# A change to a kernel

A Trainium2 kernel in Tile for eight cores. Each change is traced through the code before it is run; then its result is given, and at the end why.

## The inputs

From the reference program:

~~~python
D_MODEL = 1024
BATCH = 1
SEQ = 256
DEPTH = 2
N_ATTN = (DEPTH + 1) // 2
N_LRU = DEPTH // 2
N_DENSE = (DEPTH + 1) // 2
N_MOE = DEPTH // 2
N_HEADS = 8
HEAD_DIM = D_MODEL // N_HEADS // 2
V_DIM = 2 * HEAD_DIM
Q_BLOCK = 128
SCALE = HEAD_DIM ** -0.5
NEG_INF = -1e30
NUM_BUCKETS = 32
MAX_EXACT = NUM_BUCKETS // 2
MAX_DISTANCE = 128
D_RNN = 1280
N_LRU_BLOCKS = 10
LRU_BLOCK = D_RNN // N_LRU_BLOCKS
CONV_WIDTH = 4
LRU_C = 8.0
D_FF = 2816
N_EXPERTS = 8
TOP_K = 2
D_FF_EXPERT = 3584
NORM_EPS = 1e-6
SUBLN_EPS = 1e-5
kernel_name = "hybrid_diffattn_rglru_moe"
~~~

The reference program's inputs, by name, type and shape, before any split over the cores:

~~~text
x: bfloat16 [1, 256, 1024]
norm_mix: bfloat16 [2, 1024]
norm_ffn: bfloat16 [2, 1024]
norm_final: bfloat16 [1024]
rel_bias: bfloat16 [32, 8]
attn_w_qkv: bfloat16 [1, 1024, 3072]
attn_w_o: bfloat16 [1, 1024, 1024]
attn_lambda_q1: bfloat16 [1, 64]
attn_lambda_k1: bfloat16 [1, 64]
attn_lambda_q2: bfloat16 [1, 64]
attn_lambda_k2: bfloat16 [1, 64]
attn_subln: bfloat16 [1, 128]
lru_w_in: bfloat16 [1, 1024, 2560]
lru_conv_w: bfloat16 [1, 4, 1280]
lru_conv_b: bfloat16 [1, 1280]
lru_gate_a_w: bfloat16 [1, 10, 128, 128]
lru_gate_a_b: bfloat16 [1, 1280]
lru_gate_x_w: bfloat16 [1, 10, 128, 128]
lru_gate_x_b: bfloat16 [1, 1280]
lru_lambda: bfloat16 [1, 1280]
lru_w_out: bfloat16 [1, 1280, 1024]
ffn_w_gate: bfloat16 [1, 1024, 2816]
ffn_w_up: bfloat16 [1, 1024, 2816]
ffn_w_down: bfloat16 [1, 2816, 1024]
moe_router: bfloat16 [1, 1024, 8]
moe_w_gate: bfloat16 [1, 8, 1024, 3584]
moe_w_up: bfloat16 [1, 8, 1024, 3584]
moe_w_down: bfloat16 [1, 8, 3584, 1024]
~~~

## The kernel

This version passes the check below. Parts that the changes do not touch are left out, as marked.

~~~python
import math
import ml_dtypes
import numpy as np
import concourse.bass as bass
from concourse import mybir
f32 = mybir.dt.float32
f16 = mybir.dt.float16
bf = mybir.dt.bfloat16
i32 = mybir.dt.int32
u32 = mybir.dt.uint32
AF = mybir.ActivationFunctionType
ALU = mybir.AluOpType
AX = mybir.AxisListType
ET = mybir.EngineType
# ... lines 15 to 18 left out
AG = "R p f -> S p R f"
# ... lines 20 to 46 left out
    with tc.collective(replica_groups=ALL, shared_outs=[e for e, _ in pairs], sems=len(pairs)) as cc:
        sems = cc.sems
        incs = [cc.remote_dma_broadcast_einops(e, m, remote_sem=s, repeat=AG) for (e, m), s in zip(pairs, sems)]
        for (e, _), s, i in zip(pairs, sems, incs):
            cc.wait_inc(s, i, acquire=[e])
def _alltoall(tc, pairs):
    with tc.collective(replica_groups=ALL, shared_outs=[e for e, _ in pairs], sems=len(pairs)) as cc:
        sems = cc.sems
        incs = [cc.remote_dma_broadcast_einops(e, m, remote_sem=s, rearrange="R p S f -> S p R f") for (e, m), s in zip(pairs, sems)]
# ... lines 56 to 62 stand in the diff
    S, V, A, T, G = nc.sync, nc.vector, nc.scalar, nc.tensor, nc.gpsimd
    out = outs[0]
    def stt(o, i0, sc, i1, op0, op1, **k):
        return V.scalar_tensor_tensor(out=o, in0=i0, scalar=sc, in1=i1, op0=op0, op1=op1, **k)
    def dump(pool, ap, n):
        ob = pool.tile([128, n], bf, name="ob")
        V.tensor_copy(ob[:], ap)
        S.dma_start(out=out[0:128, 0:n], in_=ob[:])
    NT = [4 if l % 2 == 0 else 3 for l in range(8)]
# ... lines 72 to 74 left out
    def bulk(o, i, gate=None):
        d = S.dma_start(out=o, in_=i)
        if gate is not None:
            tc.add_manual_dep(d.ins, gate.ins.name, DEP, reason="behind an exchange")
        if len(issued) >= DEPTH:
            tc.add_manual_dep(d.ins, issued[-DEPTH].ins.name, DEP, reason="shallow queue")
# ... lines 81 to 85 left out
    def load_expert(pool, l):
        e = par_s + l if l % 2 == 0 else l - par_s
        st = par_s * 3 if l % 2 == 0 else par_s * 4
# ... lines 89 to 93 left out
        for w, nm in ((wgm, "moe_w_gate"), (wum, "moe_w_up")):
            src = ins[nm][0, bass.ds(e, 1), :, bass.ds(st * 128, n)].rearrange("e (k p) f -> p (e k) f", p=128)
            for q in range(2):
                pending.append((w[l][:, 4 * q:4 * q + 4, :], src[:, 4 * q:4 * q + 4, :]))
        src = ins["moe_w_down"][0, bass.ds(e, 1), bass.ds(st * 128, n), :].rearrange("e (k p) f -> p (e k) f", p=128)
# ... lines 99 to 101 left out
    with tc.sbuf_pool(name="keep", bufs=1) as keep, tc.psum_pool(name="jp", bufs=1) as jp:
        wz = keep.tile([128, 512], bf, name="wz")
        V.memset(wz[:], 0.0)
        jk = jp.tile([128, 512], f32, name="jk")
        def warm(n):
            for _ in range(n):
                T.matmul(jk[:], lhsT=wz[:, 0:128], rhs=wz[:], start=True, stop=True)
        NEARLY = 5
        with tc.sbuf_pool(name="pre", bufs=1) as pre:
            idf = keep.tile([128, 128], f32, name="idf")
            G.memset(idf[:], 1.0)
            G.affine_select(out=idf[:], in_=idf[:], pattern=[[-1, 128]], compare_op=ALU.is_equal, fill=0.0, base=0, channel_multiplier=1)
            rbv = pre.tile([33, 1], bf, name="rbv")
# ... lines 115 to 117 left out
            oneb = keep.tile([128, 128], bf, name="oneb")
            V.memset(oneb[:], 1.0)
            n05 = keep.tile([128, 2], f32, name="n05")
            V.memset(n05[:], -0.5)
            idb = keep.tile([128, 128], bf, name="idb")
            V.tensor_copy(idb[:], idf[:])
            idh = keep.tile([128, 128], f16, name="idh")
# ... lines 125 to 136 left out
            xd = ins["x"]
# ... lines 138 to 143 left out
            own = pid * 128
            ch0 = (pid % 5) * 256
            blk0 = (pid % 5) * 2
            par_s = pid % 2
            wqkv = pre.tile([128, 8, 3, 128], bf, name="wqkv")
            wq_d = ins["attn_w_qkv"][0].rearrange("(k p) (t f) -> p k t f", p=128, t=3)
            for t in range(3):
                (S, A, S)[t].dma_start(out=wqkv[:, :, t, :], in_=wq_d[:, :, t, bass.ds(own, 128)])
            rows = pre.tile([20, 128], bf, name="rows")
            xo = pre.tile([128, 2, 128], bf, name="xo")
            lam4 = pre.tile([1, 4, 64], bf, name="lam4")
            for i, nm in enumerate(["attn_lambda_q1", "attn_lambda_k1", "attn_lambda_q2", "attn_lambda_k2"]):
                G.dma_start(out=lam4[:, i, :], in_=ins[nm][:, :])
            G.dma_start(out=rows[3:4, :], in_=ins["attn_subln"][:, :])
            G.dma_start(out=rows[0:1, :], in_=ins["norm_mix"][1:2, bass.ds(own, 128)])
            G.dma_start(out=rows[1:3, :], in_=ins["norm_ffn"][:, :])
            cols0 = pre.tile([128, 8], f32, name="cols0")
            cols = keep.tile([128, 20], f32, name="cols")
            x1T = pre.tile([128, 256], f32, name="x1T")
            x2T = pre.tile([128, 256], f32, name="x2T")
            oT_all = pre.tile([128, 8, 256], f16, name="oT_all", tag="xa")
            xall_f = pre.tile([128, 8, 256], f16, name="xall_f", tag="xb")
            sall_f = pre.tile([128, 8, 2], f32, name="sall_f")
            sall_l = pre.tile([128, 8, 2], f32, name="sall_l")
            dgc = pre.tile([128, 2, 4, 128], f16, name="dgc")
            xpad = pre.tile([128, 2, 260], f16, name="xpad")
            norm_at = {}
            def finish_norm(pool, sall, tag):
                s2 = pool.tile([128, 2], f32, name="s2_" + tag)
                norm_at[tag] = V.tensor_reduce(out=s2[:], in_=sall.rearrange("p r h -> p h r"), axis=AX.X, op=ALU.add)
                V.tensor_scalar(out=s2[:], in0=s2[:], scalar1=1.0 / 1024, scalar2=1e-6, op0=ALU.mult, op1=ALU.add)
                r = pool.tile([128, 2], f32, name="r_" + tag)
                G.tensor_tensor(out=r[:], in0=s2[:], in1=n05[:], op=ALU.pow)
                return r
            def spread(pool, ps, r, tag):
                d = pool.tile([128, 2, 128], f32, name="d_" + tag)
                for h in range(2):
                    V.tensor_scalar_mul(d[:, h, :], idf[:], r[:, h:h + 1])
                for h in range(2):
                    T.matmul(ps[:, h * 128:(h + 1) * 128], lhsT=onef[:], rhs=d[:, h, :], start=True, stop=True)
            tl = keep.tile([128, 2], f32, name="tl")
            def preload(func):
                A.activation(tl[:, 0:1], onef[:, 0:1], func)
            def sumsq(pool, ps, xT, tag):
                sq = pool.tile([128, 256], bf, name="sq_" + tag)
                A.activation(sq[:], xT, AF.Square)
                for h in range(2):
                    T.matmul(ps[:, h:h + 1], lhsT=sq[:, h * 128:h * 128 + 128], rhs=oneb[:, 0:1], start=True, stop=True)
                st = pool.tile([128, 2], f32, name="st_" + tag)
                norm_at["st_" + tag] = V.tensor_copy(st[:], ps[:, 0:2])
                return st
            with tc.psum_pool(name="ps0", bufs=1) as ps0, tc.sbuf_pool(name="at", bufs=1) as at:
                warm(5)
                gp = ps0.tile([1, 384], f32, name="gp", tag="m")
                T.matmul(gp[:], lhsT=rbv[:], rhs=oh[:], start=True, stop=True)
                gb = at.tile([1, 384], bf, name="gb")
                V.tensor_copy(gb[:], gp[:])
                bias = at.tile([128, 384], bf, name="bias")
# ... lines 202 to 212 stand in the diff
                wo = pre.tile([128, 8, 128], bf, name="wo")
                bulk(wo[:], ins["attn_w_o"][0].rearrange("(k p) f -> p k f", p=128))
                wgu = [keep.tile([128, 8, 384], bf, name="wgu%d" % j, tag=("wgm5", "wum5")[j]) for j in range(2)]
                for j, nm in enumerate(("ffn_w_gate", "ffn_w_up")):
                    for q in range(2):
                        bulk(wgu[j][:, 4 * q:4 * q + 4, 0:352], ins[nm][0].rearrange("(k p) f -> p k f", p=128)[:, 4 * q:4 * q + 4, :])
                wd = keep.tile([128, 3, 1024], bf, name="wd", tag="wdm5")
                bulk(wd[:, 0:2, :], ins["ffn_w_down"][0, 0:256, :].rearrange("(t p) f -> p t f", p=128))
                bulk(wd[0:96, 2, :], ins["ffn_w_down"][0, 256:352, :])
                win = pre.tile([128, 8, 4, 128], bf, name="win")
                win_d = ins["lru_w_in"][0].rearrange("(k p) f -> p k f", p=128)
                bulk(win[:, :, 2:4, :], win_d[:, :, bass.ds(ch0 + 1280, 256)].rearrange("p k (b f) -> p k b f", f=128))
                bulk(win[:, :, 0:2, :], win_d[:, :, bass.ds(ch0, 256)].rearrange("p k (b f) -> p k b f", f=128))
                gxw = pre.tile([128, 2, 2, 128], bf, name="gxw")
                bulk(gxw[:, :, 0, :], ins["lru_gate_a_w"][0, bass.ds(blk0, 2)].rearrange("b p f -> p b f"))
                bulk(gxw[:, :, 1, :], ins["lru_gate_x_w"][0, bass.ds(blk0, 2)].rearrange("b p f -> p b f"))
                wout = pre.tile([128, 10, 128], bf, name="wout")
                bulk(wout[:], ins["lru_w_out"][0].rearrange("(k p) f -> p k f", p=128))
                gf1 = keep.tile([128, 128], bf, name="gf1")
                S.dma_start(out=gf1[:], in_=ins["norm_ffn"][1:2, :].to_broadcast([128, 128]))
                gfo = keep.tile([128, 128], bf, name="gfo")
                S.dma_start(out=gfo[:], in_=ins["norm_final"][:].unsqueeze(0).to_broadcast([128, 128]))
                S.dma_start(out=par, in_=pti[bass.ds(par_s, 1), :].to_broadcast([128, 1]))
                rt = pre.tile([128, 8], bf, name="rt")
                S.dma_start(out=rt[:], in_=ins["moe_router"][0])
                for l in range(NEARLY):
                    load_expert(keep, l)
                ss = at.tile([128, 2], f32, name="ss")
                junk = at.tile([128, 2, 1024], bf, name="junk")
                pc = ps0.tile([128, 8], bf, name="pc", tag="m")
                T.transpose(pc[:], rows0[:], idb[0:8, 0:8])
                V.tensor_copy(cols0[:], pc[:])
                stt(junk[:, 0, :], x_sb[:, 0, :], 1.0, x_sb[:, 0, :], ALU.mult, ALU.mult, accum_out=ss[:, 0:1])
                A.activation(junk[:, 1, :], x_sb[:, 1, :], AF.Square, accum_out=ss[:, 1:2])
                xT_ps = [ps0.tile([128, 4, 256], bf, name="xT_ps%d" % i) for i in range(2)]
                xgT = at.tile([128, 8, 256], f16, name="xgT")
                warm(2)
                for h in range(2):
                    for k in range(8):
                        T.transpose(xT_ps[k // 4][:, k % 4, h * 128:(h + 1) * 128], x_sb[:, h, k * 128:(k + 1) * 128], idb[:])
                t0 = at.tile([128, 2], f32, name="t0")
# ... lines 254 to 259 stand in the diff
                    else:
                        V.tensor_scalar_mul(xgT[:, k, :], xT_ps[k // 4][:, k % 4, :], cols0[:, k:k + 1])
                q_ps = [ps0.tile([128, 256], f32, name="q_ps%d" % t) for t in range(2)]
                qT = at.tile([128, 2, 256], f16, name="qT")
                for k in range(8):
# ... lines 265 to 352 stand in the diff
                for h in range(2):
                    T.transpose(xo_ps[:, h * 128:(h + 1) * 128], xo[:, h, :], idb[:])
                warm(10)
                xoT = at.tile([128, 256], f32, name="xoT")
                V.tensor_copy(xoT[:], xo_ps[:])
                xoTg = at.tile([128, 256], f32, name="xoTg")
                V.tensor_scalar_mul(xoTg[:], xoT[:], cols[:, 1:2])
                spl = pre.tile([128, 2], f32, name="spl")
                t2 = pre.tile([128, 2], f32, name="t2")
                stt(t2[:], cols[:, 8:10], -1.0, cols[:, 8:10], ALU.mult, ALU.max)
                A.activation(t2[:], t2[:], AF.Exp, scale=-1.0)
                A.activation(t2[:], t2[:], AF.Ln, bias=1.0)
                V.tensor_scalar(out=spl[:], in0=cols[:, 8:10], scalar1=-1.0, scalar2=0.0, op0=ALU.mult, op1=ALU.max)
                for b_ in range(2):
                    for j in range(4):
                        V.tensor_scalar_mul(dgc[:, b_, j, :], idh[:], cols[:, 12 + 4 * b_ + j:13 + 4 * b_ + j])
# ... lines 369 to 376 stand in the diff
                stt(xg1[:], x1_ps[:], cols[:, 1:2], xoTg[:], ALU.mult, ALU.add)
                V.tensor_tensor(out=x1T[:], in0=x1_ps[:], in1=xoT[:], op=ALU.add)
                if tap == "x1T":
                    return dump(at, x1T[:], 256)
                sp_ps = ps0.tile([128, 2], f32, name="sp_ps", tag="m")
                st1 = sumsq(pre, sp_ps, x1T[:], "f")
                pump(8, norm_at["st_f"])
                preload(AF.Silu)
                _gather(tc, [(xall_f[:], xg1[:]), (sall_f[:], st1[:])])
                warm(10)
                V.tensor_tensor(out=spl[:], in0=spl[:], in1=t2[:], op=ALU.add)
                sp4 = pre.tile([128, 2], f32, name="sp4")
                nsp4 = pre.tile([128, 2], f32, name="nsp4")
                V.tensor_scalar_mul(sp4[:], spl[:], 4.0)
                V.tensor_scalar_mul(nsp4[:], spl[:], -4.0)
                x1Tg = pre.tile([128, 256], f32, name="x1Tg")
                V.tensor_scalar_mul(x1Tg[:], x1T[:], cols[:, 0:1])
            with tc.psum_pool(name="ps1", bufs=1, reuse_waits="tile") as ps1, tc.sbuf_pool(name="ff", bufs=1, reuse_waits="tile") as ff:
# ... lines 395 to 397 left out
                aT_f = ff.tile([128, 3, 256], f16, name="aT_f")
                dT = ff.tile([128, 8, 256], f16, name="dT")
# ... lines 400 to 407 left out
                def act_f(t):
                    w = HW[t]
                    tg, tu, sg = [ff.tile([128, 256], f32, name="%s%d" % (nm, t)) for nm in ("tg", "tu", "sgf")]
                    V.tensor_tensor(out=tg[0:w], in0=gu_f[t][0:w, 0, :], in1=rfs[0:w], op=ALU.mult)
                    A.activation(sg[0:w], tg[0:w], AF.Silu)
# ... lines 413 to 420 left out
                spread(ff, rf, r1, "f")
# ... lines 422 to 425 left out
                down_f(0)
                up_f(2)
                act_f(2)
                down_f(1)
                warm(2)
                down_f(2)
                for i in range(4):
                    dT_at = (A.copy if i % 2 else V.tensor_copy)(dT[:, 2 * i:2 * i + 2, :], dn[i][:])
                dall = pre.tile([128, 8, 256], f16, name="dall", tag="xc")
# ... lines 435 to 441 stand in the diff
                xg2 = pre.tile([128, 256], f16, name="xg2")
                stt(xg2[:], x2_ps[:], cols[:, 0:1], x1Tg[:], ALU.mult, ALU.add)
                V.tensor_tensor(out=x2T[:], in0=x2_ps[:], in1=x1T[:], op=ALU.add)
                if tap == "x2T":
                    return dump(ff, x2T[:], 256)
                sp2_ps = ps1.tile([128, 2], f32, name="sp2_ps", tag="gu_f1")
                st2 = sumsq(pre, sp2_ps, x2T[:], "l")
                pump(8, norm_at["st_l"])
                preload(AF.Exp)
                xall_l = pre.tile([128, 8, 256], f16, name="xall_l", tag="xa")
                _gather(tc, [(xall_l[:], xg2[:]), (sall_l[:], st2[:])])
# ... lines 453 to 455 left out
                x2o = keep.tile([128, 2, 128], f32, name="x2o")
                V.tensor_copy(x2o[:], x2o_ps[:])
                warm(9)
            with tc.psum_pool(name="ps2", bufs=1, reuse_waits="tile") as ps2, tc.sbuf_pool(name="lr", bufs=1, reuse_waits="tile") as lr:
                def t22(nm, dt=f32):
                    return lr.tile([128, 2, 256], dt, name=nm)
                y, xc = t22("y", f16), t22("xc", f16)
                ta, ti, av, a2, tz, hs, gg, g2 = [t22(n) for n in ("ta", "ti", "av", "a2", "tz", "hs", "gg", "g2")]
                yall = [pre.tile([128, 8, 256], f16, name="yall%d" % b, tag=("xb", "xc")[b]) for b in range(2)]
                rb = ps2.tile([128, 256], f32, name="rb")
                rbs = lr.tile([128, 256], f32, name="rbs")
                xb_ps = [ps2.tile([128, 256], f32, name="xb_ps%d" % i) for i in range(2)]
                gt_ps = [ps2.tile([128, 256], f32, name="gt_ps%d" % i) for i in range(2)]
# ... lines 469 to 511 stand in the diff
                V.tensor_tensor(out=a2[:, 1, :], in0=a2[:, 1, :], in1=ti[:, 1, :], op=ALU.mult)
                for b_ in range(2):
                    V.tensor_tensor_scan(out=hs[:, b_, :], data0=av[:, b_, :], data1=a2[:, b_, :], initial=0.0, op0=ALU.mult, op1=ALU.add)
                    y_at = stt(y[:, b_, :], hs[:, b_, :], 0.5, gg[:, b_, :], ALU.mult, ALU.mult)
                if tap == "y":
                    return dump(lr, y[:].rearrange("p a f -> p (a f)"), 512)
                _gather(tc, [(yall[b_][:], y[:, b_, :]) for b_ in range(2)])
                pump(3, y_at)
                warm(26)
                x3T_ps = ps2.tile([128, 256], f32, name="x3T_ps", tag="xb_ps0")
                x3_ps = ps2.tile([128, 2, 128], f32, name="x3_ps", tag="cv_ps0")
                for b_ in range(2):
                    for R in range(5):
                        T.matmul(x3T_ps[:], lhsT=wout[:, 2 * R + b_, :], rhs=yall[b_][:, R, :], start=b_ + R == 0, stop=b_ == 1 and R == 4)
                    for h in range(2):
                        for R in range(5):
                            T.matmul(x3_ps[:, h, :], lhsT=yall[b_][:, R, h * 128:h * 128 + 128], rhs=wout[:, 2 * R + b_, :],
                                     start=b_ + h + R == 0, stop=b_ + h == 2 and R == 4)
                x3T = lr.tile([128, 256], f32, name="x3T")
                V.tensor_tensor(out=x3T[:], in0=x3T_ps[:], in1=x2T[:], op=ALU.add)
# ... lines 532 to 543 stand in the diff
                if tap == "x3":
                    return dump(lr, x3o[:].rearrange("p a f -> p (a f)"), 256)
# ... lines 546 to 552 stand in the diff
            sgs = [mo.tile([128, 256], bf, name="sg%d" % i) for i in range(2)]
            ybs = [mo.tile([128, 8, 256], f16, name="yb%d" % i) for i in range(2)]
# ... lines 555 to 575 stand in the diff
            M = mo.tile([128, 2, 8], bf, name="M")
            for h in range(2):
                V.max(out=m8[:, h, :], in_=lg[:, h, :])
            for h in range(2):
                V.max_index(out=i8[:, h, :], in_max=m8[:, h, :], in_values=lg[:, h, :])
            i8f = mo.tile([128, 2, 2], f32, name="i8f")
            V.tensor_copy(i8f[:], i8[:, :, 0:2])
            V.tensor_tensor(out=oh2[:], in0=iof[:].unsqueeze(1).unsqueeze(1).to_broadcast([128, 2, 2, 8]),
                            in1=i8f[:].unsqueeze(3).to_broadcast([128, 2, 2, 8]), op=ALU.is_equal)
            V.tensor_tensor(out=M[:], in0=oh2[:, :, 0, :], in1=oh2[:, :, 1, :], op=ALU.add)
            pos_ps = ps3.tile([128, 3, 8], f32, name="pos_ps", tag="dp0")
            T.matmul(pos_ps[:, 0, :], lhsT=tri[:], rhs=M[:, 0, :], start=True, stop=True)
            T.matmul(pos_ps[:, 1, :], lhsT=oneb[:], rhs=M[:, 0, :], start=True, stop=False)
            T.matmul(pos_ps[:, 1, :], lhsT=tri[:], rhs=M[:, 1, :], start=False, stop=True)
            T.matmul(pos_ps[:, 2, :], lhsT=oneb[:], rhs=M[:, 0, :], start=True, stop=False)
            T.matmul(pos_ps[:, 2, :], lhsT=oneb[:], rhs=M[:, 1, :], start=False, stop=True)
            warm(4)
            rM = mo.tile([128, 2, 8], f32, name="rM")
            V.tensor_tensor(out=rM[:], in0=M[:], in1=rr[:].unsqueeze(2).to_broadcast([128, 2, 8]), op=ALU.mult)
            pos = mo.tile([128, 3, 8], f32, name="pos")
            V.tensor_copy(pos[:], pos_ps[:])
            cnt = pos[:, 2, :]
            regi = mo.tile([1, 16], i32, name="regi")
            V.tensor_scalar_max(regi[:, 0:8], cnt[0:1], 1.0)
            P = [mo.tile([128, 2, 256], bf, name="P%d" % l, tag="P%d" % (l % 2)) for l in range(8)]
# ... lines 601 to 606 left out
            pairc = mo.tile([128, 4], f32, name="pairc")
            base = mo.tile([128, 4], f32, name="base")
            V.tensor_tensor(out=pairc[:], in0=pos[:, 2, 0::2], in1=pos[:, 2, 1::2], op=ALU.add)
            V.memset(base[:, 0:1], 0.0)
            for j in range(3):
                V.tensor_tensor(out=base[:, j + 1:j + 2], in0=base[:, j:j + 1], in1=pairc[:, j:j + 1], op=ALU.add)
            off = mo.tile([128, 2, 8], f32, name="off")
            V.tensor_copy(off[:, 0, 0::2], base[:])
            V.tensor_copy(off[:, 1, 1::2], base[:])
            V.tensor_tensor(out=off[:, 0, 1::2], in0=base[:], in1=pos[:, 2, 0::2], op=ALU.add)
            V.tensor_tensor(out=off[:, 1, 0::2], in0=base[:], in1=pos[:, 2, 1::2], op=ALU.add)
# ... lines 618 to 620 left out
            Y = mo.tile([128, 8, 768], f16, name="Y")
            xg = [mo.tile([128, 8, 256], bf, name="xgm%d" % l, tag="xgm%d" % (l % 2)) for l in range(8)]
            ac = [mo.tile([128, 4, 256], bf, name="ac%d" % l, tag="ac%d" % (l % 2)) for l in range(8)]
            sT = [T.shape_register(i) for i in range(3)]
            sA = [A.shape_register(i) for i in range(6)]
            def load(eng, i, lo, hi):
                return nc.s_assert_within(eng.value_load(regi[0:1, i:i + 1]), lo, hi, skip_runtime_bounds_check_because="counts of 256 tokens, at least 1, and their sums below 512")
# ... lines 628 to 732 left out
            def combine_transposed(o):
                pga = pgas[o]
                Gp = ps3.tile([128, 4, 256], f16, name="Gp%d" % o, tag="dp%d" % o)
                for q in range(4):
                    for h in range(2):
                        T.transpose(Gp[:, q, h * 128:h * 128 + 128], pga[:, h, q * 128:q * 128 + 128], idh[:])
                for q in range(4):
                    (A.copy if q % 2 else V.tensor_copy)(Gma[:, o, q], Gp[:, q])
            def all_background():
                yield from build_p(2)
                yield from build_p(3)
                for i, _ in enumerate(slots()):
# ... lines 745 to 753 left out
            def step(n):
                for _ in range(n):
                    next(background, None)
# ... lines 757 to 759 left out
            for l in range(8):
                up(l, 0)
                step(1)
# ... lines 763 to 765 left out
                if l == 7:
                    vo6.append(load(V, 14, 0, 512))
                    vo7.append(load(V, 15, 0, 512))
                    vo7.append(load(A, 15, 0, 512))
# ... lines 770 to 772 left out
                step(1)
# ... lines 774 to 777 left out
                up(l, 2)
                step(1)
                if 0 < l < 7:
                    down(l - 1, [3])
                if l < 7:
                    gather(l + 1, 2)
                if NT[l] == 4:
                    up(l, 3)
# ... lines 786 to 795 stand in the diff
            Yt = keep.tile([128, 2, 4, 128], f16, name="Yt", tag="wgm3")
            for i in range(2):
                for o in range(2):
                    yp = ps3.tile([128, 2, 128], f32, name="yp%d%d" % (i, o), tag=("ga0", "ga1", "dp0", "dp1")[2 * i + o])
                    for q in range(2):
                        for k in range(4):
                            T.matmul(yp[:, q, :], lhsT=yr[i][:, 2 * k + o, q * 128:q * 128 + 128], rhs=idh[:], start=k == 0, stop=k == 3)
                    (A.copy if o else V.tensor_copy)(Yt[:, o, 2 * i:2 * i + 2, :], yp[:])
            x4o = mo.tile([128, 2, 128], f32, name="x4o")
            pay = mo.tile([128, 2, 128], bf, name="pay")
            payf = mo.tile([128, 2], f32, name="payf")
            sj = mo.tile([128, 2, 128], f32, name="sj")
            for h in range(2):
                xp = ps3.tile([128, 128], f32, name="xp%d" % h, tag="gu%d" % h)
                for n_, (q, o) in enumerate([(q, o) for q in range(4) for o in range(2)]):
                    T.matmul(xp[:], lhsT=Gma[:, o, q, h * 128:h * 128 + 128], rhs=Yt[:, o, q, :], start=n_ == 0, stop=n_ == 7)
                V.tensor_tensor(out=x4o[:, h, :], in0=xp[:], in1=x3o[:, h, :], op=ALU.add)
                V.tensor_tensor(out=pay[:, h, :], in0=x4o[:, h, :], in1=gfo[:], op=ALU.mult)
                A.activation(sj[:, h, :], x4o[:, h, :], AF.Square, accum_out=payf[:, h:h + 1])
            if tap == "x4":
                return dump(mo, x4o[:].rearrange("p a f -> p (a f)"), 256)
            pfall = mo.tile([128, 8, 2], f32, name="pfall")
            pall = keep.tile([128, 8, 256], bf, name="pall", tag="wdm2")
            _gather(tc, [(pfall[:], payf[:]), (pall[:], pay[:].rearrange("p a f -> p (a f)"))])
            pv = pall[:].rearrange("p r (a f) -> p a r f", a=2)
            fs = mo.tile([128, 2], f32, name="fs")
            V.tensor_reduce(out=fs[:], in_=pfall[:].rearrange("p r a -> p a r"), axis=AX.X, op=ALU.add)
            V.tensor_scalar(out=fs[:], in0=fs[:], scalar1=1.0 / 1024, scalar2=1e-6, op0=ALU.mult, op1=ALU.add)
            fr = mo.tile([128, 2], f32, name="fr")
            G.tensor_tensor(out=fr[:], in0=fs[:], in1=n05[:], op=ALU.pow)
            ob = keep.tile([128, 2, 1024], bf, name="ob", tag="wgm1")
            for h in range(2):
                V.tensor_scalar_mul(ob[:, h, :].rearrange("p (r f) -> p r f", r=8), pv[:, h], fr[:, h:h + 1])
                (S, A)[h].dma_start(out=out[0, h * 128:h * 128 + 128, :], in_=ob[:, h, :])
~~~

## The check

Each version is built for the chip and then run in the instruction-level simulator with its race detector on. The run must end, and the outputs must be finite and agree with the reference within bounds. A version can fail by a data race, a semaphore race, a deadlock, NaN or inf, wrong values, a read of memory that it has not written, or a refusal by the build. The simulator fills memory that was never written with NaN and refuses most reads of bytes that still belong to an earlier tile. Tile gives a tile its slot at its first write; tiles of one tag take their slots in the order in which the code first writes them, while other ready work may be reordered; a deadlock over slots is found when the kernel is built. The race detector takes semaphore waits and drains, with what follows from them, as order. Queue order serves between TensorE's matmuls and transposes, except in the row-tile case below; on another engine it does not order a compute instruction's write after an earlier compute instruction's read, whatever the distance. It also counts as data races, when nothing orders them, two engines on one PSUM bank and 32-partition quadrant, reads included; two matmuls from different row tiles of one tiling mode into one bank and quadrant; and two Pool instructions in which different Q7 cores both read or both write the same 16 partitions, the cores being counted from each operand's start partition. A wait on an engine's compute instruction covers its earlier compute instructions. Most reads of SBUF or PSUM bytes last written under another tensor's name are refused, padding included.

## Change 1, to the kernel above

~~~diff
--- before.py
+++ after.py
@@ -56,7 +56,7 @@
         for (e, _), s, i in zip(pairs, sems, incs):
             cc.wait_inc(s, i, acquire=[e])
 def kernel(tc, ins, outs, tap=None):
-    with tc.manual_schedule(engines={ET.PE, ET.Activation, ET.DVE, ET.SP}):
+    with tc.manual_schedule(engines={ET.PE, ET.Activation, ET.DVE, ET.SP, ET.Pool}):
         _body(tc, ins, outs, tap)
 def _body(tc, ins, outs, tap):
     nc = tc.nc
@@ -202,11 +202,6 @@
                 gba = gb[:]
                 for o0, lo, n in ((255, 0, 128), (127, 128, 256)):
                     S.dma_start(out=bias[:, lo:lo + n], in_=bass.AP(tensor=gba.tensor, offset=gba.offset + o0, ap=[list(gba.ap[0]), [-1, 128], [1, n]]))
-                for i, nm in enumerate(["lru_gate_a_b", "lru_gate_x_b", "lru_lambda", "lru_conv_b"]):
-                    S.dma_start(out=rows[4 + 2 * i:6 + 2 * i, :], in_=ins[nm][0, bass.ds(ch0, 256)].rearrange("(b f) -> b f", f=128))
-                for b_ in range(2):
-                    S.dma_start(out=rows[12 + 4 * b_:16 + 4 * b_, :], in_=ins["lru_conv_w"][0, :, bass.ds(ch0 + 128 * b_, 128)])
-                S.dma_start(out=xo[:], in_=xd[0].rearrange("(h p) d -> p h d", p=128)[:, :, bass.ds(own, 128)])
                 pti = nc.inline_tensor(np.array([[0.0], [1.0]], np.float32))
                 par_t = keep.tile([128, 1], f32, name="par_t")
                 par = par_t[:]
@@ -254,6 +249,11 @@
                 V.tensor_scalar(out=t0[:], in0=ss[:], scalar1=1.0 / 1024, scalar2=1e-6, op0=ALU.mult, op1=ALU.add)
                 r0 = at.tile([128, 2], f32, name="r0")
                 G.tensor_tensor(out=r0[:], in0=t0[:], in1=n05[:], op=ALU.pow)
+                for i, nm in enumerate(["lru_gate_a_b", "lru_gate_x_b", "lru_lambda", "lru_conv_b"]):
+                    G.dma_start(out=rows[4 + 2 * i:6 + 2 * i, :], in_=ins[nm][0, bass.ds(ch0, 256)].rearrange("(b f) -> b f", f=128))
+                for b_ in range(2):
+                    G.dma_start(out=rows[12 + 4 * b_:16 + 4 * b_, :], in_=ins["lru_conv_w"][0, :, bass.ds(ch0 + 128 * b_, 128)])
+                G.dma_start(out=xo[:], in_=xd[0].rearrange("(h p) d -> p h d", p=128)[:, :, bass.ds(own, 128)])
                 for k in (0, 4, 1, 5, 2, 6, 3, 7):
                     if k in (5, 6, 7):
                         A.mul(xgT[:, k, :], xT_ps[1][:, k - 4, :], cols0[:, k:k + 1])
@@ -265,88 +265,97 @@
                     T.matmul(q_ps[0][:], lhsT=wqkv[:, k, 0, :], rhs=xgT[:, k, :], start=k == 0, stop=k == 7)
                 rB = ps0.tile([128, 256], f32, name="rB", tag="xT_ps0")
                 spread(at, rB, r0, "a")
+                lp = at.tile([1, 2, 64], f32, name="lp")
+                V.tensor_tensor(out=lp[:], in0=lam4[:, 0::2, :], in1=lam4[:, 1::2, :], op=ALU.mult)
+                ls = at.tile([1, 2], f32, name="ls")
+                V.tensor_reduce(out=ls[:], in_=lp[:], axis=AX.X, op=ALU.add)
+                le = at.tile([1, 2], f32, name="le")
+                A.activation(le[:], ls[:], AF.Exp)
                 rBs = at.tile([128, 256], f32, name="rBs")
                 V.tensor_copy(rBs[:], rB[:])
                 stt(qT[:, 0, :], q_ps[0][:], 0.125, rBs[:], ALU.mult, ALU.mult)
                 for k in range(8):
                     T.matmul(q_ps[1][:], lhsT=wqkv[:, k, 1, :], rhs=xgT[:, k, :], start=k == 0, stop=k == 7)
                 V.tensor_tensor(out=qT[:, 1, :], in0=q_ps[1][:], in1=rBs[:], op=ALU.mult)
-                lp = at.tile([1, 2, 64], f32, name="lp")
-                V.tensor_tensor(out=lp[:], in0=lam4[:, 0::2, :], in1=lam4[:, 1::2, :], op=ALU.mult)
-                ls = at.tile([1, 2], f32, name="ls")
-                V.tensor_reduce(out=ls[:], in_=lp[:], axis=AX.X, op=ALU.add)
-                le = at.tile([1, 2], f32, name="le")
-                A.activation(le[:], ls[:], AF.Exp)
+                v_ps = ps0.tile([128, 2, 128], f32, name="v_ps", tag="xT_ps1")
+                v = at.tile([128, 2, 128], f16, name="v")
+                for k in range(8):
+                    T.matmul(v_ps[:, 0, :], lhsT=xgT[:, k, 0:128], rhs=wqkv[:, k, 2, :], start=k == 0, stop=k == 7)
+                RNG = [(0, 128), (128, 384)]
+                sc = [ps0.tile([128, 2, hi - lo], f32, name="sc%d" % lo) for lo, hi in RNG]
+                for qb in range(2):
+                    lo, hi = RNG[qb]
+                    for c in range(2):
+                        T.matmul(sc[qb][:, c, :], lhsT=idb[:], rhs=bias[:, lo:hi], start=c == 0, stop=False)
+                for qb in range(2):
+                    lo, hi = RNG[qb]
+                    for c in range(2):
+                        T.matmul(sc[qb][:, c, :], lhsT=qT[64 * c:64 * c + 64, 0, qb * 128:qb * 128 + 128],
+                                 rhs=qT[64 * c:64 * c + 64, 1, 0:hi - lo], start=False, stop=c == 1)
                 nl = at.tile([1, 1], f32, name="nl")
                 stt(nl[:], le[:, 1:2], -0.2, le[:, 0:1], ALU.add, ALU.subtract)
                 nl_ps = ps0.tile([128, 1], f32, name="nl_ps", tag="m")
                 T.matmul(nl_ps[:], lhsT=onef[0:1, :], rhs=nl[:], start=True, stop=True)
                 nlb = at.tile([128, 1], f32, name="nlb")
-                V.tensor_copy(nlb[:], nl_ps[:])
-                sc = ps0.tile([128, 2, 512], f32, name="sc")
-                for c in range(2):
-                    T.matmul(sc[:, c, 0:384], lhsT=idb[:], rhs=bias[:], start=True, stop=False)
-                v_ps = ps0.tile([128, 2, 128], f32, name="v_ps", tag="xT_ps1")
-                v = at.tile([128, 2, 128], f16, name="v")
-                for k in range(8):
-                    T.matmul(v_ps[:, 0, :], lhsT=xgT[:, k, 0:128], rhs=wqkv[:, k, 2, :], start=k == 0, stop=k == 7)
-                RNG = [(0, 128), (128, 384)]
-                for qb in range(2):
-                    lo, hi = RNG[qb]
-                    for c in range(2):
-                        T.matmul(sc[:, c, lo:hi], lhsT=qT[64 * c:64 * c + 64, 0, qb * 128:qb * 128 + 128],
-                                 rhs=qT[64 * c:64 * c + 64, 1, 0:hi - lo], start=False, stop=qb == 1)
                 for k in range(8):
                     T.matmul(v_ps[:, 1, :], lhsT=xgT[:, k, 128:256], rhs=wqkv[:, k, 2, :], start=k == 0, stop=k == 7)
                 mx = [at.tile([128, 2], f32, name="mx%d" % i) for i in range(2)]
                 sm = [at.tile([128, 2], f32, name="sm%d" % i) for i in range(2)]
-                p_sb = at.tile([128, 2, 384], f16, name="p_sb")
-                a_sb = at.tile([128, 384], f16, name="a_sb")
-                so = at.tile([128, 2], f32, name="so")
+                p_sb = [at.tile([128, 2, hi - lo], f16, name="p_sb%d" % lo) for lo, hi in RNG]
                 oT = at.tile([128, 256], f16, name="oT")
                 for qb in range(2):
-                    lo, hi = RNG[qb]
-                    V.tensor_reduce(out=mx[qb][:], in_=sc[:, :, lo:hi], axis=AX.X, op=ALU.max, negate=True)
+                    V.tensor_reduce(out=mx[qb][:], in_=sc[qb][:], axis=AX.X, op=ALU.max, negate=True)
                     for c in range(2):
-                        A.activation(p_sb[:, c, lo:hi], sc[:, c, lo:hi], AF.Exp, bias=mx[qb][:, c:c + 1], accum_out=sm[qb][:, c:c + 1])
-                    if qb == 0:
-                        A.mul(v[:, 0, :], v_ps[:, 0, :], r0[:, 0:1])
-                A.mul(v[:, 1, :], v_ps[:, 1, :], r0[:, 1:2])
-                aT_ps = ps0.tile([128, 3, 128], f16, name="aT_ps", tag="q_ps0")
-                aT = at.tile([128, 3, 128], f16, name="aT")
-                o_ps = ps0.tile([128, 2, 128], f32, name="o_ps", tag="q_ps1")
-                on = at.tile([128, 2, 128], f16, name="on")
-                oj = at.tile([128, 2, 128], f32, name="oj")
-                tmp = {}
-                for nm in ("rs", "cf", "e0", "to", "ro"):
-                    tmp[nm] = at.tile([128, 2], f32, name="t_" + nm)
-                warm(4)
-                BL = [[0], [1, 2]]
-                for qb in range(2):
-                    lo, hi = RNG[qb]
-                    s0 = sm[qb][:, 0:1]
-                    c_ = slice(qb, qb + 1)
-                    V.reciprocal(tmp["rs"][:, c_], sm[qb][:, 1:2])
-                    stt(tmp["cf"][:, c_], s0, nlb[:], tmp["rs"][:, c_], ALU.mult, ALU.mult)
-                    stt(a_sb[:, lo:hi], p_sb[:, 1, lo:hi], tmp["cf"][:, c_], p_sb[:, 0, lo:hi], ALU.mult, ALU.add)
-                    stt(tmp["e0"][:, c_], s0, 1e-5 / 0.64, s0, ALU.mult, ALU.mult)
-                    for b_ in BL[qb]:
-                        T.transpose(aT_ps[:, b_, :], a_sb[:, b_ * 128:b_ * 128 + 128], idh[:])
-                    V.tensor_copy(aT[:, BL[qb][0]:BL[qb][-1] + 1, :], aT_ps[:, BL[qb][0]:BL[qb][-1] + 1, :])
-                    for j, b_ in enumerate(BL[qb]):
-                        T.matmul(o_ps[:, qb, :], lhsT=aT[:, b_, :], rhs=v[:, j, :], start=j == 0, stop=b_ == BL[qb][-1])
-                    A.activation(oj[:, qb, :], o_ps[:, qb, :], AF.Square, accum_out=so[:, c_])
-                    stt(tmp["to"][:, c_], so[:, c_], 1.0 / 128 / 0.64, tmp["e0"][:, c_], ALU.mult, ALU.add)
-                    G.tensor_tensor(out=tmp["ro"][:, c_], in0=tmp["to"][:, c_], in1=n05[:, 0:1], op=ALU.pow)
-                warm(4)
+                        A.activation(p_sb[qb][:, c, :], sc[qb][:, c, :], AF.Exp, bias=mx[qb][:, c:c + 1], accum_out=sm[qb][:, c:c + 1])
+                V.tensor_copy(nlb[:], nl_ps[:])
                 pc1 = ps0.tile([128, 20], bf, name="pc1", tag="m")
                 T.transpose(pc1[:], rows[:], idb[0:20, 0:20])
+                for h in range(2):
+                    A.mul(v[:, h, :], v_ps[:, h, :], r0[:, h:h + 1])
+                BL = [[0], [0, 1]]
+                a_sb = [at.tile([128, 128 * (1 + q)], f16, name="a_sb%d" % q) for q in range(2)]
+                aT_ps = [ps0.tile([128, 1 + q, 128], f16, name="aT_ps%d" % q, tag=("q_ps0", "sc0")[q]) for q in range(2)]
+                aT = [at.tile([128, 1 + q, 128], f16, name="aT%d" % q) for q in range(2)]
+                o_ps = [ps0.tile([128, 128], f32, name="o_ps%d" % q, tag=("q_ps1", "sc128")[q]) for q in range(2)]
+                oT_ps = [ps0.tile([128, 128], f16, name="oT_ps%d" % q, tag="xT_ps%d" % q) for q in range(2)]
+                on = [at.tile([128, 128], f16, name="on%d" % q) for q in range(2)]
+                oj = [at.tile([128, 128], f32, name="oj%d" % q) for q in range(2)]
+                tmp = [{nm: at.tile([128, 1], f32, name="t_%s%d" % (nm, q)) for nm in ("rs", "cf", "e0", "so", "to", "ro")} for q in range(2)]
+                warm(2)
+                def mix(q):
+                    s0, t_ = sm[q][:, 0:1], tmp[q]
+                    V.reciprocal(t_["rs"][:], sm[q][:, 1:2])
+                    stt(t_["cf"][:], s0, nlb[:], t_["rs"][:], ALU.mult, ALU.mult)
+                    stt(a_sb[q][:], p_sb[q][:, 1, :], t_["cf"][:], p_sb[q][:, 0, :], ALU.mult, ALU.add)
+                    stt(t_["e0"][:], s0, 1e-5 / 0.64, s0, ALU.mult, ALU.mult)
+                    for b_ in BL[q]:
+                        T.transpose(aT_ps[q][:, b_, :], a_sb[q][:, b_ * 128:b_ * 128 + 128], idh[:])
+                def weigh(q):
+                    V.tensor_copy(aT[q][:], aT_ps[q][:])
+                    for b_ in BL[q]:
+                        T.matmul(o_ps[q][:], lhsT=aT[q][:, b_, :], rhs=v[:, b_, :], start=b_ == 0, stop=b_ == q)
+                    A.activation(oj[q][:], o_ps[q][:], AF.Square, accum_out=tmp[q]["so"][:])
+                def root(q):
+                    stt(tmp[q]["to"][:], tmp[q]["so"][:], 1.0 / 128 / 0.64, tmp[q]["e0"][:], ALU.mult, ALU.add)
+                    G.tensor_tensor(out=tmp[q]["ro"][:], in0=tmp[q]["to"][:], in1=n05[:, 0:1], op=ALU.pow)
+                def scaled(q):
+                    V.tensor_scalar_mul(on[q][:], o_ps[q][:], tmp[q]["ro"][:])
+                    T.transpose(oT_ps[q][:], on[q][:], idh[:])
+                def put(q):
+                    return V.tensor_scalar_mul(oT[:, q * 128:q * 128 + 128], oT_ps[q][:], cols[:, 3:4])
+                mix(0)
+                weigh(0)
                 V.tensor_copy(cols[:], pc1[:])
-                oT_ps = ps0.tile([128, 2, 128], f16, name="oT_ps", tag="xT_ps0")
-                for qb in range(2):
-                    V.tensor_scalar_mul(on[:, qb, :], o_ps[:, qb, :], tmp["ro"][:, qb:qb + 1])
-                    T.transpose(oT_ps[:, qb, :], on[:, qb, :], idh[:])
-                    oT_at = V.tensor_scalar_mul(oT[:, qb * 128:qb * 128 + 128], oT_ps[:, qb, :], cols[:, 3:4])
+                mix(1)
+                root(0)
+                weigh(1)
+                warm(3)
+                scaled(0)
+                root(1)
+                put(0)
+                warm(2)
+                scaled(1)
+                oT_at = put(1)
                 _gather(tc, [(oT_all[:], oT[:])])
                 pump(1, oT_at)
                 xo_ps = ps0.tile([128, 256], bf, name="xo_ps", tag="m")
@@ -369,8 +378,8 @@
                 V.memset(xpad[:], 0.0)
                 hb = pre.tile([128, 4], f32, name="hb")
                 V.tensor_scalar_mul(hb[:], cols[:, 4:8], 0.5)
-                rtg = pre.tile([128, 8], f32, name="rtg")
-                x1_ps = ps0.tile([128, 256], f32, name="x1_ps", tag="xT_ps1")
+                rtg = pre.tile([128, 16], f32, name="rtg")
+                x1_ps = ps0.tile([128, 256], f32, name="x1_ps", tag="xT_ps0")
                 for k in range(8):
                     T.matmul(x1_ps[:], lhsT=wo[:, k, :], rhs=oT_all[:, k, :], start=k == 0, stop=k == 7)
                 xg1 = pre.tile([128, 256], f16, name="xg1")
@@ -435,7 +444,9 @@
                 _alltoall(tc, [(dall[:], dT[:])])
                 pump(1, dT_at)
                 warm(13)
-                V.tensor_scalar_mul(rtg[:], rt[:], cols[:, 2:3])
+                V.tensor_scalar_mul(rtg[:, 0:8], rt[:], cols[:, 2:3])
+                for j in range(2):
+                    V.tensor_copy(rtg[:, 8 + j:16:2], rtg[:, 1 - j:8:2])
                 x2_ps = ps1.tile([128, 256], f32, name="x2_ps", tag="gu_f0")
                 for k in range(8):
                     T.matmul(x2_ps[:], lhsT=idh[:], rhs=dall[:, k, :], start=k == 0, stop=k == 7)
@@ -469,43 +480,57 @@
                 cv_ps = [ps2.tile([128, 256], f32, name="cv_ps%d" % i) for i in range(2)]
                 r2 = finish_norm(lr, sall_l[:], "l")
                 load_expert(keep, 5)
-                for k in range(8):
-                    T.matmul(xb_ps[0][:], lhsT=win[:, k, 2, :], rhs=xall_l[:, k, :], start=k == 0, stop=k == 7)
-                spread(lr, rb, r2, "l")
-                V.tensor_copy(rbs[:], rb[:])
-                for k in range(8):
-                    T.matmul(xb_ps[1][:], lhsT=win[:, k, 3, :], rhs=xall_l[:, k, :], start=k == 0, stop=k == 7)
-                for b_ in range(2):
+                def proj(ps, j, ks):
+                    for k in ks:
+                        T.matmul(ps[:], lhsT=win[:, k, j, :], rhs=xall_l[:, k, :], start=k == 0, stop=k == 7)
+                def pad(b_):
                     V.tensor_tensor(out=xpad[:, b_, 3:259], in0=xb_ps[b_][:], in1=rbs[:], op=ALU.mult)
+                def conv(b_):
                     for j in range(4):
                         T.matmul(cv_ps[b_][:], lhsT=dgc[:, b_, j, :], rhs=xpad[:, b_, j:j + 256], start=j == 0, stop=j == 3)
                     A.activation(xc[:, b_, :], cv_ps[b_][:], AF.Identity, bias=cols[:, 10 + b_:11 + b_])
-                for k in range(2):
-                    T.matmul(gt_ps[0][:], lhsT=win[:, k, 0, :], rhs=xall_l[:, k, :], start=k == 0, stop=False)
                 gx_ps = [[None, None], [None, None]]
-                for b_ in range(2):
+                def gates(b_):
                     for j in range(2):
                         gx_ps[b_][j] = ps2.tile([128, 256], f32, name="gx%d%d" % (b_, j), tag="%s_ps%d" % (("xb", "cv")[j], b_))
                         T.matmul(gx_ps[b_][j][:], lhsT=gxw[:, b_, j, :], rhs=xc[:, b_, :], start=True, stop=True)
-                for b_ in range(2):
-                    for k in range(2 - 2 * b_, 8):
-                        T.matmul(gt_ps[b_][:], lhsT=win[:, k, b_, :], rhs=xall_l[:, k, :], start=k == 0, stop=k == 7)
+                proj(xb_ps[0], 2, range(4))
+                spread(lr, rb, r2, "l")
+                V.tensor_copy(rbs[:], rb[:])
+                proj(xb_ps[0], 2, range(4, 8))
+                pad(0)
+                proj(xb_ps[1], 3, range(4))
+                conv(0)
+                proj(xb_ps[1], 3, range(4, 8))
+                pad(1)
+                gates(0)
+                proj(gt_ps[0], 0, range(2))
+                conv(1)
+                proj(gt_ps[0], 0, range(2, 6))
+                gates(1)
+                proj(gt_ps[0], 0, range(6, 8))
+                proj(gt_ps[1], 1, range(8))
                 for b_ in range(2):
                     A.activation(ta[:, b_, :], gx_ps[b_][0][:], AF.Tanh, scale=0.5, bias=hb[:, b_:b_ + 1])
                     A.activation(av[:, b_, :], ta[:, b_, :], AF.Exp, scale=nsp4[:, b_:b_ + 1], bias=nsp4[:, b_:b_ + 1])
                     A.activation(tz[:, b_, :], ta[:, b_, :], AF.Tanh, scale=sp4[:, b_:b_ + 1], bias=sp4[:, b_:b_ + 1])
-                for b_ in range(2):
                     A.activation(ti[:, b_, :], gx_ps[b_][1][:], AF.Tanh, scale=0.5, bias=hb[:, 2 + b_:3 + b_])
-                for b_ in range(2):
+                def a_part(b_):
+                    V.tensor_tensor(out=a2[:, b_, :], in0=av[:, b_, :], in1=av[:, b_, :], op=ALU.mult)
+                    stt(tz[:, b_, :], a2[:, b_, :], 1.0, tz[:, b_, :], ALU.add, ALU.mult)
+                def g_part(b_):
                     V.tensor_tensor(out=gg[:, b_, :], in0=gt_ps[b_][:], in1=rbs[:], op=ALU.mult)
-                    V.tensor_tensor(out=a2[:, b_, :], in0=av[:, b_, :], in1=av[:, b_, :], op=ALU.mult)
                     V.tensor_tensor(out=g2[:, b_, :], in0=gg[:, b_, :], in1=gg[:, b_, :], op=ALU.mult)
-                    stt(tz[:, b_, :], a2[:, b_, :], 1.0, tz[:, b_, :], ALU.add, ALU.mult)
                     stt(g2[:, b_, :], g2[:, b_, :], 1.0 / 0.044715, gg[:, b_, :], ALU.add, ALU.mult)
                     A.activation(g2[:, b_, :], g2[:, b_, :], AF.Tanh, scale=0.044715 * math.sqrt(2.0 / math.pi))
+                a_part(0)
+                g_part(0)
+                g_part(1)
+                a_part(1)
+                for b_ in range(2):
+                    A.activation(a2[:, b_, :], tz[:, b_, :], AF.Sqrt, scale=0.25)
                 for b_ in range(2):
                     stt(ti[:, b_, :], ti[:, b_, :], 1.0, xc[:, b_, :], ALU.add, ALU.mult)
-                    A.activation(a2[:, b_, :], tz[:, b_, :], AF.Sqrt, scale=0.25)
                 for b_ in range(2):
                     stt(gg[:, b_, :], g2[:, b_, :], 1.0, gg[:, b_, :], ALU.add, ALU.mult)
                 V.tensor_tensor(out=a2[:, 0, :], in0=a2[:, 0, :], in1=ti[:, 0, :], op=ALU.mult)
@@ -532,12 +557,12 @@
                 sq3 = lr.tile([128, 256], bf, name="sq3")
                 A.activation(sq3[:], x3T[:], AF.Square)
                 preload(AF.Silu)
-                lg_ps = ps2.tile([128, 2, 9], f32, name="lg_ps", tag="xb_ps1")
-                for h in range(2):
-                    T.matmul(lg_ps[:, h, 0:8], lhsT=x3T[:, h * 128:h * 128 + 128], rhs=rtg[:], start=True, stop=True)
-                for h in range(2):
-                    T.matmul(lg_ps[:, h, 8:9], lhsT=sq3[:, h * 128:h * 128 + 128], rhs=oneb[:, 0:1], start=True, stop=True)
-                st3 = lr.tile([128, 18], f32, name="st3")
+                lg_ps = ps2.tile([128, 2, 17], f32, name="lg_ps", tag="xb_ps1")
+                for h in range(2):
+                    T.matmul(lg_ps[:, h, 0:16], lhsT=x3T[:, h * 128:h * 128 + 128], rhs=rtg[:], start=True, stop=True)
+                for h in range(2):
+                    T.matmul(lg_ps[:, h, 16:17], lhsT=sq3[:, h * 128:h * 128 + 128], rhs=oneb[:, 0:1], start=True, stop=True)
+                st3 = lr.tile([128, 34], f32, name="st3")
                 V.tensor_copy(st3[:], lg_ps[:].rearrange("p a f -> p (a f)"))
                 x3o = keep.tile([128, 2, 128], f32, name="x3o")
                 V.tensor_tensor(out=x3o[:], in0=x3_ps[:], in1=x2o[:], op=ALU.add)
@@ -546,7 +571,7 @@
                 x3g = keep.tile([128, 256], f16, name="x3g")
                 x3g_at = V.tensor_tensor(out=x3g[:].rearrange("p (a f) -> p a f", a=2), in0=x3o[:], in1=gf1[:].unsqueeze(1).to_broadcast([128, 2, 128]), op=ALU.mult)
                 x3all = keep.tile([128, 8, 256], f16, name="x3all", tag="x3all")
-                st3all = keep.tile([128, 8, 18], f32, name="st3all")
+                st3all = keep.tile([128, 8, 34], f32, name="st3all")
                 _gather(tc, [(st3all[:], st3[:]), (x3all[:], x3g[:])])
                 warm(8)
         with tc.sbuf_pool(name="mo", bufs=1, reuse_waits="tile") as mo, tc.psum_pool(name="ps3", bufs=1, reuse_waits="tile") as ps3:
@@ -555,21 +580,18 @@
             gus = [ps3.tile([128, 2, 256], f32, name="gu%d" % i) for i in range(3)]
             for z in sgs + gus:
                 V.memset(z[:], 0.0)
-            for z in ybs:
-                G.memset(z[:], 0.0)
-            st = mo.tile([128, 2, 9], f32, name="st")
-            V.tensor_reduce(out=st[:].rearrange("p a f -> p (a f)"), in_=st3all[:].rearrange("p r f -> p f r"), axis=AX.X, op=ALU.add)
             load_expert(mo, 6)
             load_expert(keep, 7)
             pump(99, x3g_at)
+            sv = st3all[:].rearrange("p r (a f) -> p a f r", a=2)
+            lg = mo.tile([128, 2, 8], f32, name="lg")
+            V.tensor_reduce(out=lg[:], in_=sv[:, :, bass.ds(par_s * 8, 8), :], axis=AX.X, op=ALU.add)
             rr = mo.tile([128, 2], f32, name="rr")
-            V.tensor_scalar(out=rr[:], in0=st[:, :, 8], scalar1=1.0 / 1024, scalar2=1e-6, op0=ALU.mult, op1=ALU.add)
+            V.tensor_reduce(out=rr[:], in_=sv[:, :, 16, :], axis=AX.X, op=ALU.add)
+            V.tensor_scalar(out=rr[:], in0=rr[:], scalar1=1.0 / 1024, scalar2=1e-6, op0=ALU.mult, op1=ALU.add)
             G.tensor_tensor(out=rr[:], in0=rr[:], in1=n05[:], op=ALU.pow)
-            dl = mo.tile([128, 2, 8], f32, name="dl")
-            lg = mo.tile([128, 2, 8], f32, name="lg")
-            for j in range(2):
-                V.tensor_tensor(out=dl[:, :, j::2], in0=st[:, :, 1 - j:8:2], in1=st[:, :, j:8:2], op=ALU.subtract)
-            stt(lg[:], dl[:], par, st[:, :, 0:8], ALU.mult, ALU.add)
+            for z in ybs:
+                G.memset(z[:], 0.0)
             m8 = mo.tile([128, 2, 8], f32, name="m8")
             i8 = mo.tile([128, 2, 8], u32, name="i8")
             oh2 = mo.tile([128, 2, 2, 8], f32, name="oh2")
@@ -786,10 +808,10 @@
                     step(1)
                 if l < 7:
                     gather(l + 1, 3)
-            step(99)
             down_last()
             yr = [keep.tile([128, 8, 256], f16, name="yr%d" % i, tag=("wgm2", "wum2")[i]) for i in range(2)]
             _alltoall(tc, [(yr[i][:], Y[:, :, i * 256:i * 256 + 256]) for i in range(2)])
+            step(99)
             combine_transposed(0)
             combine_transposed(1)
             warm(4)
~~~

### Trace

1. The diff, hunk by hunk.
 - `manual_schedule` gains `ET.Pool`, so Pool keeps written order.
 - The loads of `rows[4:20]` and `xo` leave the SP queue.
 - They return on Pool, after the `r0` pow.
 - Attention: the lambda arithmetic moves earlier. `sc` [128,2,512] f32 becomes `sc0` [128,2,128] and `sc128` [128,2,256]. `p_sb`, `a_sb`, `aT`, `o_ps`, `on`, `oj` and `tmp` are split per query block. PSUM tags in use are `q_ps0`, `q_ps1`, `sc0`, `sc128`, `xT_ps0`, `xT_ps1` and `m`.
 - `rtg` widens to 16; `x1_ps` moves to tag `xT_ps0`.
 - `rtg` is filled in two parts.
 - The LRU block is reordered through `proj`, `pad`, `conv`, `gates`, `a_part` and `g_part`.
 - `lg_ps` becomes [128,2,17], `st3` 34 wide, `st3all` [128,8,34].
 - Routing: `lg` is reduced from a slice at `par_s * 8`; the `ybs` memsets move after the `rr` pow.
 - `step(99)` moves behind the `yr` exchange.

2. Pool order. The printed Pool sequence is the set-up memsets, `affine_select` and loads, the `r0` pow, seven loads, `root(0)`, `root(1)`, later norm pows, the `rr` pow, the `ybs` memsets, then the `fr` pow. Does an earlier Pool instruction need a later one? The `r0` pow needs `t0` from DVE, and that comes from `ss`, which needs only `x_sb`. The seven loads read DRAM. `root(0)` needs `so` from `weigh(0)`. No printed back edge exists. Which engine issues the collectives is not printed, so nothing is concluded from that.

3. The moved loads. `rows[4 + 2 * i:6 + 2 * i, :]` covers rows 4 to 11 for i=0..3, and `rows[12 + 4 * b_:16 + 4 * b_, :]` covers 12 to 19. Rows 0 to 3 keep their printed Pool loads. All 20 rows are named before `T.transpose(pc1[:], rows[:], idb[0:20, 0:20])`, which reads them under the same name, so Tile supplies the wait. `xo` is loaded before its transposes into `xo_ps`. Closed.

4. PSUM capacity in `ps0`. `jk` takes one bank, and `m`, `xT_ps0`, `xT_ps1`, `q_ps0`, `q_ps1` take five. The old `sc` was 2×512×4 = 4096 bytes, two banks. `sc0` is 1024 bytes and `sc128` is 2048 bytes, one padded bank each. The total is still eight banks, so space is closed.

5. Slot order by tag.
 - `m`: `gp`, `pc`, `nl_ps`, `pc1`, `xo_ps`, `sp_ps`. The `pc1` transpose waits for `V.tensor_copy(nlb[:], nl_ps[:])`, which sits on DVE after the two max reductions. Those need only score matmuls issued earlier on the PE.
 - `xT_ps0`: the transposes, `rB`, `oT_ps0`, `x1_ps`. `rB` is released by the `rBs` copy, `oT_ps0` by `put(0)`.
 - `xT_ps1`: the transposes, `v_ps`, `oT_ps1`. The two `A.mul` reads of `v_ps` precede `scaled(1)`.
 - `sc0`: scores, then `aT_ps1`; the Exp reads precede `mix(1)`. `sc128`: scores, then `o_ps1` in `weigh(1)`.
 No cycle of slots is seen.

6. Accumulation bits in the new score banks. For qb=0, `T.matmul(sc[qb][:, c, :], lhsT=idb[:], rhs=bias[:, lo:hi], start=c == 0, stop=False)` runs c=0 with start, clearing the bank's bits and setting columns 0 to 127. Then c=1 without start finds columns 128 to 255 clear and overwrites. For qb=1 the same holds with 256-column halves. The later score matmuls have `start=False` and add. Does c=1 lose its bias? It does not, because no second start falls in the bank. The numbers are right as far as the bits go.

7. Array rows of those matmuls. The bias matmuls use K=128. The score matmuls read `lhsT=qT[64 * c:64 * c + 64, 0, ...]` and `rhs=qT[64 * c:64 * c + 64, 1, ...]`. For c=0 the operands start at partition 0, so the matmul is on row tile 0-63; for c=1 they start at partition 64, so it is on row tile 64-127. Both have K=64 and 128 output columns, hence one tiling mode. Where do the outputs land?
 - Before: `sc[:, c, lo:hi]` in a [128,2,512] f32 tile. Stepping c moves 512×4 = 2048 bytes, one whole bank, so each row tile had its own bank.
 - After, qb=0: c=0 writes bytes 0-511 of `sc0`, c=1 writes bytes 512-1023. One bank, all four quadrants.
 - After, qb=1: c=0 writes bytes 0-1023 of `sc128`, c=1 writes 1024-2047. Again one bank.
 So the former 512 padding was what kept the row tiles apart.

8. Does anything order the pair? The PE issues qb=0 c=0, qb=0 c=1, qb=1 c=0, qb=1 c=1 with nothing between. All wait on the same `qT` writes and none waits on another PE instruction. The Trainium skill's PSUM page states that different row tiles may not access one PSUM bank at the same time, that software must synchronise them, and that two such writes to one bank and quadrant raise a collision. Disjoint columns do not help, since the conflict goes by bank and quadrant. Tile gives two TensorE instructions queue order only, which does not serve across row tiles. The check names this pair as a data race. The finding stands for both query blocks, on every schedule, because PE order is manual.

9. The remaining attention code. `mix`, `weigh` and `scaled` use full K=128 operands. The block lists `[[0], [0, 1]]` index into per-block tiles of width 128 and 256, matching `p_sb` widths. `aT_ps` f16 transposes have even runs. `rhs=v[:, b_, :]` for q=1 uses both token halves, for q=0 only the first. No further fault.

10. LRU. `proj(xb_ps[0], 2, range(4))`, then `spread` into `rb`, another bank, then `range(4, 8)`: start falls at k=0 and stop at k=7 once. `gt_ps[0]` goes 0-1, 2-5, 6-7. `gates(b)` reuses `xb_ps` after `pad(b)` and `cv_ps` after `conv(b)`'s Identity read. `a2[:, 0, :]` is overwritten by Sqrt only after `a_part(0)` has used it for `tz`. Closed.

11. Routing. `rtg[:, 8 + j:16:2]` takes four columns from `rtg[:, 1 - j:8:2]`: column 8 holds expert 1, column 9 expert 0, so odd cores read swapped pairs at offset 8. This matches the old `lg` formula. Column 16 holds the sum of squares; 2×17 = 34 agrees with `st3`. Whether the builder accepts `par_s` as a DVE register offset is not shown.

12. `step(99)`. The generator's remaining items and `down_last` are among lines left out, so whether the exchange of `Y` depends on them cannot be settled here.

13. Weighing. The row-tile pair of step 8 is certain, comes early in the kernel, and does not depend on timing of other engines. The unseen points in steps 2, 11 and 12 are only possible. The forecast is a PSUM data race between the c=0 and c=1 score matmuls in `sc0`, then again in `sc128`.

Verdict before the run: it fails with a data race (chance of passing: 4 in 100).

### Result

The version failed with a data race.

~~~text
concourse.bass_interp.WorkerRaceCondition: Worker process crashed during simulation: 1 (exit code 1), 2 (exit code 1), 3 (exit code 1), 4 (exit code 1), 5 (exit code 1), 6 (exit code 1), 7 (exit code 1), 8 (exit code 1)
Worker 1 raised bass_rust.PsumBankConflict: PSUM bank conflict (core 0): PE WRITE(sc0_324) and the earlier PE WRITE(sc0_324) both use PSUM bank 6, partitions 0-31, and nothing orders them: the earlier instruction is PE instruction #110 and engine PE is only synchronized with PE instructions through #84. PSUM collision: two Tensor Engine matmuls from different row tiles (stationary operands at SBUF partitions 0 and 64, tiling mode 64x128) write the same PSUM bank quadrant (partitions 0-127 and 0-127) without ordering. The PE array runs different row tiles of one tiling mode concurrently; on trn [cut]
Prior Instruction I-330 :  PE Matmult wait:S[DVE_88]>=23 out=[dt.float32@sc0_324_set:[[256, 128], [1, 128]]] in=[dt.float16@qT_281_set+256:[[512, 64], [1, 128]], dt.float16@qT_281_set:[[512, 64], [1, 128]]] start_tensor_calc=False stop_tensor_calc=False tile_size=(64, 128) tile_position=(0, 0) ldweights=False  layer=timed_kernel
Current Instruction I-331 :  PE Matmult out=[dt.float32@sc0_324_set+128:[[256, 128], [1, 128]]] in=[dt.float16@qT_281_set+33024:[[512, 64], [1, 128]], dt.float16@qT_281_set+32768:[[512, 64], [1, 128]]] start_tensor_calc=False stop_tensor_calc=True tile_size=(64, 128) tile_position=(64, 0) ldweights=False  update:S[PE_88]+=14 layer=timed_kernel
Prior Instruction Traceback:
File "kernel.py", line 60, in kernel
_body(tc, ins, outs, tap)
File "kernel.py", line 293, in _body
T.matmul(sc[qb][:, c, :], lhsT=qT[64 * c:64 * c + 64, 0, qb * 128:qb * 128 + 128],
~~~

## Trying a fix

Steps 7 and 8 already found this fault. PE instructions I-330 and I-331, stationary operands at partitions 0 and 64, mode 64x128, both write `sc0_324` in bank 6 unordered. A repair must separate the c=0 and c=1 score banks for both query blocks, within eight banks.

~~~diff
--- before.py
+++ after.py
@@ -283,14 +283,14 @@
                     T.matmul(v_ps[:, 0, :], lhsT=xgT[:, k, 0:128], rhs=wqkv[:, k, 2, :], start=k == 0, stop=k == 7)
                 RNG = [(0, 128), (128, 384)]
-                sc = [ps0.tile([128, 2, hi - lo], f32, name="sc%d" % lo) for lo, hi in RNG]
+                sc = [[ps0.tile([128, hi - lo], f32, name="sc%d_%d" % (lo, c), tag=("q_ps%d" if lo == 0 else "sc%d") % c) for c in range(2)] for lo, hi in RNG]
                 for qb in range(2):
                     lo, hi = RNG[qb]
                     for c in range(2):
-                        T.matmul(sc[qb][:, c, :], lhsT=idb[:], rhs=bias[:, lo:hi], start=c == 0, stop=False)
+                        T.matmul(sc[qb][c][:], lhsT=idb[:], rhs=bias[:, lo:hi], start=True, stop=False)
                 for qb in range(2):
                     lo, hi = RNG[qb]
                     for c in range(2):
-                        T.matmul(sc[qb][:, c, :], lhsT=qT[64 * c:64 * c + 64, 0, qb * 128:qb * 128 + 128],
-                                 rhs=qT[64 * c:64 * c + 64, 1, 0:hi - lo], start=False, stop=c == 1)
+                        T.matmul(sc[qb][c][:], lhsT=qT[64 * c:64 * c + 64, 0, qb * 128:qb * 128 + 128],
+                                 rhs=qT[64 * c:64 * c + 64, 1, 0:hi - lo], start=False, stop=True)
                 nl = at.tile([1, 1], f32, name="nl")
                 stt(nl[:], le[:, 1:2], -0.2, le[:, 0:1], ALU.add, ALU.subtract)
@@ -305,7 +305,8 @@
                 oT = at.tile([128, 256], f16, name="oT")
                 for qb in range(2):
-                    V.tensor_reduce(out=mx[qb][:], in_=sc[qb][:], axis=AX.X, op=ALU.max, negate=True)
                     for c in range(2):
-                        A.activation(p_sb[qb][:, c, :], sc[qb][:, c, :], AF.Exp, bias=mx[qb][:, c:c + 1], accum_out=sm[qb][:, c:c + 1])
+                        V.tensor_reduce(out=mx[qb][:, c:c + 1], in_=sc[qb][c][:], axis=AX.X, op=ALU.max, negate=True)
+                    for c in range(2):
+                        A.activation(p_sb[qb][:, c, :], sc[qb][c][:], AF.Exp, bias=mx[qb][:, c:c + 1], accum_out=sm[qb][:, c:c + 1])
                 V.tensor_copy(nlb[:], nl_ps[:])
                 pc1 = ps0.tile([128, 20], bf, name="pc1", tag="m")
@@ -317,5 +318,5 @@
                 aT_ps = [ps0.tile([128, 1 + q, 128], f16, name="aT_ps%d" % q, tag=("q_ps0", "sc0")[q]) for q in range(2)]
                 aT = [at.tile([128, 1 + q, 128], f16, name="aT%d" % q) for q in range(2)]
-                o_ps = [ps0.tile([128, 128], f32, name="o_ps%d" % q, tag=("q_ps1", "sc128")[q]) for q in range(2)]
+                o_ps = [ps0.tile([128, 128], f32, name="o_ps%d" % q, tag=("q_ps1", "sc1")[q]) for q in range(2)]
                 oT_ps = [ps0.tile([128, 128], f16, name="oT_ps%d" % q, tag="xT_ps%d" % q) for q in range(2)]
                 on = [at.tile([128, 128], f16, name="on%d" % q) for q in range(2)]
~~~

Each of the four score tiles gets its own bank and its own starting bias matmul, so row tiles never share one. The first block reuses `q_ps0` and `q_ps1` after `qT` is formed; the total stays eight banks. Slot order still runs scores, Exp, then `aT_ps` and `o_ps`. The main risk is a second fault hidden by the early stop, in the routing or behind the moved `step(99)`, whose left-out lines cannot be checked. Chance of passing: 77 in 100.

The patched version passed the check.

The run confirms that the row-tile conflict is gone and that nothing hidden behind it fails the check; no chip ran the patched version. The patch cures the fault. It gives up the single `V.tensor_reduce` per block that took the maxima of both c at once, each c having its own maximum before and after. The first block's bias matmuls now wait for the reads of `q_ps0` and `q_ps1` that form `qT`. "A repair must separate" is too strong: an enforced wait between the paired matmuls would also do.

## Why change 1 failed

The deciding rule stands in the message and in the Trainium skill's PSUM page: queue order does not separate two row tiles of one tiling mode in one bank and quadrant. Before the change, `sc = ps0.tile([128, 2, 512], f32, name="sc")` put a whole bank between the two values of c. That page measured error 1004 at four or more fp32 columns per matmul; these write 128, so a chip is harmed.

The trace in hindsight. Steps 7 and 8 decided it, down to the byte ranges.

Step 1 is only half right in saying that the lambda arithmetic moves earlier: `lp`, `ls` and `le` do, while `nl`, `nl_ps` and `nlb` now come after the score matmuls. The verdict does not rest on it.

Step 8's claim about both query blocks is confirmed for `sc0` only; `sc128` was not reached. Steps 2, 11 and 12 left doubts: the Pool order, the `par_s` offset in the `lg` reduction, and `step(99)` behind the exchange. The failing version was built before it was simulated, so the builder does take the `par_s` offset; its run stopped too early to settle the rest. The patched version keeps those lines unchanged and passed, which settles them for the check.

To carry over. When a PSUM tile is narrowed or split, recompute the byte step between slices written by matmuls whose operands start at different partitions: unless a wait or an explicit drain orders them, two row tiles of one tiling mode must not write the same bank and 32-partition quadrant, because neither disjoint columns nor PE queue order separates them. Outputs over all 128 partitions, as here, touch every quadrant, so without a wait or an explicit drain each row tile of one tiling mode needs its own bank.
